# A change to a kernel

A Trainium2 kernel in Tile for eight cores. Each change is traced through the code before it is run; then its result is given, and at the end why.

## The inputs

From the reference program:

~~~python
D_MODEL = 2048
BATCH = 1
SEQ = 256
DEPTH = 1
POOL_WINDOWS = (2, 4, 8, 16)
POOL_GROUPS = 4
POOL_GROUP_DIM = D_MODEL // 16
POOL_WIDTH = POOL_GROUPS * POOL_GROUP_DIM
SB_HEAD_DIM = 128
SB_HEADS = D_MODEL // 256
SB_WIDTH = SB_HEADS * SB_HEAD_DIM
SB_BLOCK = 128
GLA_HEADS = 4
GLA_DK = D_MODEL // 16
GLA_DV = D_MODEL // 16
GLA_KEY_WIDTH = GLA_HEADS * GLA_DK
GLA_WIDTH = GLA_HEADS * GLA_DV
GLA_RANK = 16
GLA_TAU = 16.0
GLA_CHUNK = 64
N_BRANCH = 3
D_FF = ((8 * D_MODEL // 3 + 255) // 256) * 256
RMS_EPS = 1e-6
IN_WIDTHS = (POOL_WIDTH, SB_WIDTH, SB_WIDTH, SB_WIDTH,
             GLA_KEY_WIDTH, GLA_KEY_WIDTH, GLA_WIDTH, GLA_WIDTH, GLA_RANK,
             N_BRANCH * D_MODEL)
IN_COLS = POOL_WIDTH + 3 * SB_WIDTH + 2 * GLA_KEY_WIDTH + 2 * GLA_WIDTH + GLA_RANK + N_BRANCH * D_MODEL
kernel_name = "hybrid_pool_stickbreak_gla_gated"
_first_inputs = setup_float32
_narrow_inputs = setup_float32
~~~

The reference program's inputs, by name, type and shape, before any split over the cores:

~~~text
x: bfloat16 [1, 256, 2048]
c: bfloat16 [1, 2048]
w_ada: bfloat16 [1, 2048, 12288]
b_ada: bfloat16 [1, 12288]
g_norm1: bfloat16 [1, 2048]
w_in: bfloat16 [1, 2048, 11792]
w_pool: bfloat16 [1, 4, 128, 128]
pool_scale: bfloat16 [1, 4, 128]
sb_q_gain: bfloat16 [1, 128]
sb_k_gain: bfloat16 [1, 128]
gla_w_a2: bfloat16 [1, 16, 512]
gla_b_a2: bfloat16 [1, 512]
gla_out_gain: bfloat16 [1, 128]
w_br_pool: bfloat16 [1, 512, 2048]
w_br_sb: bfloat16 [1, 1024, 2048]
w_br_gla: bfloat16 [1, 512, 2048]
w_out: bfloat16 [1, 2048, 2048]
g_norm2: bfloat16 [1, 2048]
w_ff_gate: bfloat16 [1, 2048, 5632]
w_ff_up: bfloat16 [1, 2048, 5632]
w_ff_down: bfloat16 [1, 5632, 2048]
~~~

## The kernel

This version passes the check below. Parts that the changes do not touch are left out, as marked.

~~~python
import numpy as np
import ml_dtypes
from concourse import mybir, bass
import concourse.replica_groups as rg
BF = mybir.dt.bfloat16
F32 = mybir.dt.float32
U8 = mybir.dt.uint8
AF = mybir.ActivationFunctionType
OP = mybir.AluOpType
P = 128
D = 2048
KT = 16
FF = 704
EPS = 1e-6
LEVELS = (64, 32, 16, 8, 4, 2, 1)
RSP = float(P ** -0.5)
def input_shard_spec():
    return {}
def _consts():
    j = np.arange(P)[:, None]
    i = np.arange(P)[None, :]
    lower = (j > i).astype(np.uint8)
# ... lines 23 to 31 left out
    for g, w in enumerate((2, 4, 8, 16)):
        t = np.arange(256)[None, :]
        s = np.arange(256)[:, None]
        m = ((s <= t) & (s > t - w)) / np.minimum(t + 1, w) - (s == t)
        pool[g, :, :256] = m[:128]
# ... lines 37 to 41 left out
def kernel(tc, ins, outs):
# ... lines 43 to 46 left out
    pool_d = nc.inline_tensor(pool_np, name="pool_tab")
    par_d = nc.inline_tensor(par_np, name="par_tab")
    eye_d = nc.inline_tensor(np.eye(P, dtype=np.uint8), name="eye_tab")
    pid = nc.sync.partition_id()
    par = pid % 2
    pg = pid // 2
    vpid = nc.vector.partition_id()
    tpid = nc.tensor.partition_id()
    vpar, tpar = vpid % 2, tpid % 2
    hb, vhb, thb = (pid // 2) % 2, (vpid // 2) % 2, (tpid // 2) % 2
    w_in = ins["w_in"][0]
    w_ada = ins["w_ada"][0]
    x = ins["x"][0]
    last = []
    def after(a, b):
        tc.add_manual_dep(a.ins, b.ins.name,
                          mybir.DependencyInfo(mybir.DependencyClass.Sync, mybir.DependencyReason.DATA), reason="order")
    def wload(dst, src, depth=3, gate=None):
        i_ = nc.sync.dma_start(out=dst, in_=src)
        if gate is not None:
            after(i_, gate)
        elif len(last) >= depth:
            after(i_, last[-depth])
        last.append(i_)
        return i_
    def kload(dst, src, parts=2, gate=None):
        v = src.rearrange("(k p) c -> p k c", p=P)
        n = dst.shape[1] // parts
        for h in range(parts):
            wload(dst[:, h * n:(h + 1) * n, :], v[:, h * n:(h + 1) * n, :], gate=gate if h == 0 else None)
    with tc.sbuf_pool(name="w", bufs=1) as wp, tc.sbuf_pool(name="s", bufs=1) as sp, \
            tc.psum_pool(name="ps", bufs=8) as pp:
        def ps(name, shape=None, dt=F32):
            return pp.tile(shape or [P, 512], dt, name=name, tag="p", bufs=8)
        def w8(name, n=256):
            return wp.tile([P, KT, n], BF, name=name, tag="w8", bufs=6)
        stg = sp.tile([P, P], BF, name="stg")
        nc.vector.memset(stg[:], 0.0)
        eye8 = sp.tile([P, P], U8, name="eye8")
        spid = nc.scalar.partition_id()
        spar = spid % 2
        shb = (spid // 2) % 2
        nc.scalar.dma_start(out=eye8[:], in_=eye_d[:, :])
        nc.scalar.dma_start(out=stg[0:16, :], in_=ins["c"][0].rearrange("(k i) -> k i", i=P))
        wa_own = sp.tile([P, 2, 16], BF, name="wa_own")
        nc.scalar.dma_start(out=stg[32:33, :], in_=ins["sb_q_gain"][:, :])
        nc.scalar.dma_start(out=stg[33:34, :], in_=ins["sb_k_gain"][:, :])
        dmy = sp.tile([P, 1], F32, name="dmy")
        dmo = sp.tile([P, 1], F32, name="dmo")
        nc.vector.memset(dmy[:], 0.0)
        def preload(f):
            nc.scalar.activation(dmo[:], dmy[:], f)
        preload(AF.Tanh)
        gpid = nc.gpsimd.partition_id()
        gpar = gpid % 2
        nc.gpsimd.dma_start(out=stg[35:36, :], in_=ins["gla_out_gain"][:, :])
        nc.gpsimd.dma_start(out=stg[34:35, :], in_=ins["pool_scale"][0, bass.ds(gpid // 2, 1), :])
        nc.gpsimd.dma_start(out=wa_own[:], in_=w_in[bass.ds(gpid * 256, 256), 5632:5648].rearrange("(c p) a -> p c a", p=P))
        xt = []
        for t in range(2):
            xt_ = sp.tile([P, D], BF, name=f"x{t}", tag=f"e{t}")
            wload(xt_[:], x[t * P:(t + 1) * P, :])
            xt.append(xt_)
        bada = ins["b_ada"][0].rearrange("(j r c i) -> j r c i", j=6, r=8, c=2)
        nc.sync.dma_start(out=stg[16:28, :], in_=bada[:, bass.ds(pid, 1)].rearrange("j r c i -> j (r c) i"))
        nc.sync.dma_start(out=stg[28:30, :], in_=ins["g_norm1"][0, bass.ds(pid * 256, 256)].rearrange("(c i) -> c i", i=P))
        nc.sync.dma_start(out=stg[30:32, :], in_=ins["g_norm2"][0, bass.ds(pid * 256, 256)].rearrange("(c i) -> c i", i=P))
        wada = {}
        def load_ada(j):
            wada[j] = w8(f"wada{j}")
            kload(wada[j][:], w_ada[:, bass.ds(pid * 256 + j * D, 256)])
        load_ada(1)
        wada[0] = w8("wada0")
        wada0_src = w_ada[:, bass.ds(pid * 256, 256)].rearrange("(k p) c -> p k c", p=P)
        wload(wada[0][:, 0:12], wada0_src[:, 0:12])
        wload(wada[0][:, 12:16], wada0_src[:, 12:16])
        mod = sp.tile([P, 12], F32, name="mod")
        m1f = sp.tile([P, 20], F32, name="m1")
        m1 = m1f[:].bitcast(BF)
        m1rf = sp.tile([P, 8, 20], F32, name="m1r")
        m1r = m1rf[:].bitcast(BF)
        g4 = sp.tile([P, 4, 256], BF, name="g4")
        sg = sp.tile([P, 256], BF, name="sg")
        qk = sp.tile([P, 2, 256], F32, name="qk")
        snd = sp.tile([P, 256], F32, name="snd", tag="k1", bufs=2)
        vn = sp.tile([P, 2, 256], BF, name="vn")
        snv = sp.tile([P, 256], BF, name="snv")
        ys = [sp.tile([P, 256], BF, name=f"ys{i}") for i in range(2)]
        yr = [sp.tile([P, 8, 256], BF, name=f"yr{i}") for i in range(2)]
        ms = [sp.tile([P, 2, P], BF, name=f"ms{t}") for t in range(2)]
        mr = [sp.tile([P, 8, 2, P], BF, name=f"mr{t}") for t in range(2)]
        XW = (129, 130)
        xsf = [sp.tile([P, XW[t]], F32, name=f"xs{t}") for t in range(2)]
        xs = [b[:].bitcast(BF) for b in xsf]
        xrf = [sp.tile([P, 8, XW[t]], F32, name=f"xr{t}") for t in range(2)]
        xr = [b[:].bitcast(BF) for b in xrf]
        os_ = [sp.tile([P, 256], BF, name=f"os{t}") for t in range(2)]
        or_ = [mr[t][:].rearrange("p r c f -> p r (c f)") for t in range(2)]
        fr = [yr[t][:].rearrange("p r f -> p (r f)").rearrange("p (c r f) -> p c r f", c=2, r=8) for t in range(2)]
        wblk = {}
        def load_blk(name, off, width=P):
            if width == 256:
                wblk[name] = w8(name)
                kload(wblk[name][:], w_in[:, bass.ds(off, width)])
            else:
                wblk[name] = wp.tile([P, KT, width], BF, name=f"w_{name}", tag="w4", bufs=6)
                kload(wblk[name][:], w_in[:, bass.ds(off, width)])
        wA = w8("wA", 272)
        wA_src = w_in[:, bass.ds(pid // 4 * 256 + (1 - hb * par) * (hb * 1024 + par * 512 + 3584), 256)].rearrange("(k p) c -> p k c", p=P)
        wload(wA[:, 0:12, 0:256], wA_src[:, 0:12])
        cst8 = sp.tile([P, 17 * P], U8, name="cst8")
        pmat = sp.tile([P, 384], BF, name="pmat")
        parc = sp.tile([P, 2], F32, name="parc")
        wa2 = sp.tile([16, P], BF, name="wa2")
        ba2 = sp.tile([1, P], BF, name="ba2")
        wpool = sp.tile([P, P], BF, name="wpool")
        nc.sync.dma_start(out=wa2[:], in_=ins["gla_w_a2"][0][:, bass.ds(pg * 128, 128)])
        nc.sync.dma_start(out=ba2[:], in_=ins["gla_b_a2"][:, bass.ds(pg * 128, 128)])
        nc.sync.dma_start(out=parc[:], in_=par_d[bass.ds(pid, 1)].rearrange("g s t -> (g s) t"))
        wload(wA[:, 12:16, 0:256], wA_src[:, 12:16])
        gA = len(last) - 1
        wload(cst8[:], cst_d[:, :])
        load_blk("X", pg * 256 + par * 1024 + 512, 256)
        nc.sync.dma_start(out=wpool[:], in_=ins["w_pool"][0][bass.ds(pg, 1)].rearrange("g c d -> (g c) d"))
        nc.sync.dma_start(out=pmat[:], in_=pool_d[bass.ds(pg, 1)].rearrange("g s t -> (g s) t"))
        load_blk("C", pg * 128 + par * (pg * 128 - 2560) + 5120, 256)
        xo = sp.tile([P, 2, 256], BF, name="xo")
        for j in range(2):
            load_blk(f"G{j}", pid * 256 + (5648 + j * D), 256)
        ident = sp.tile([P, P], F32, name="ident")
        identb = sp.tile([P, P], BF, name="identb")
        nc.vector.tensor_copy(out=identb[:], in_=eye8[:])
        nc.vector.tensor_copy(out=ident[:], in_=eye8[:])
        ones = sp.tile([P, P], BF, name="ones")
        nc.vector.memset(ones[:], 1.0)
        mhalf = sp.tile([P, 2], F32, name="mhalf")
        nc.vector.memset(mhalf[:], -0.5)
        col = sp.tile([P, 40], F32, name="col")
        th = sp.tile([P, KT], F32, name="th")
        hc = sp.tile([P, KT], F32, name="hc")
        cT = sp.tile([P, KT], BF, name="cT")
        qgs = sp.tile([P, 1], F32, name="qgs")
        BAD, G1, G2, QG, KG, PSC, OG = 16, 28, 30, 32, 33, 34, 35
        def small():
            pst = ps("pst", [P, P], BF)
            nc.tensor.transpose(pst[:], stg[:], identb[:])
            nc.vector.tensor_copy(out=col[:], in_=pst[:, 0:40])
            nc.scalar.activation(th[:], col[:, 0:16], AF.Tanh, scale=0.5)
            nc.vector.tensor_scalar(out=hc[:], in0=col[:, 0:16], scalar1=0.5, scalar2=None, op0=OP.mult)
            nc.vector.scalar_tensor_tensor(out=cT[:], in0=th[:], scalar=1.0, in1=hc[:], op0=OP.add, op1=OP.mult)
            nc.vector.tensor_scalar(out=qgs[:], in0=col[:, QG:QG + 1], scalar1=RSP, scalar2=None, op0=OP.mult)
        def rsqrt_mean(buf):
            nc.gpsimd.tensor_tensor(out=buf, in0=buf, in1=mhalf[:, 0:buf.shape[-1]], op=OP.pow)
        def ada(j, dst=None):
            pm = [ps(f"pm{c}") for c in range(2)]
            for k in range(KT):
                for c in range(2):
                    nc.tensor.matmul(pm[c][:, 0:1], wada[j][:, k, c * P:(c + 1) * P], cT[:, k:k + 1],
                                     start=(k == 0), stop=(k == KT - 1))
            dst = mod[:, 2 * j:2 * j + 2] if dst is None else dst
            for c in range(2):
                i = BAD + 2 * j + c
                w_ = nc.vector.tensor_tensor(out=dst[:, c:c + 1], in0=pm[c][:, 0:1], in1=col[:, i:i + 1], op=OP.add)
            return w_
        shared = [m1rf[:], g4[:, 1:4], qk[:, 1], vn[:, 1]] + [b[:] for b in yr + mr + xrf]
        with tc.collective(replica_groups=[list(range(8))], shared_outs=shared, sems=17) as cc:
            sems = list(cc.sems)
            def bcast(dst, src, repeat=None, rearrange=None):
                s = sems.pop()
                inc = cc.remote_dma_broadcast_einops(dst, src, remote_sem=s, repeat=repeat, rearrange=rearrange)
                cc.wait_inc(s, inc, acquire=[dst])
            blks = [nc.cur_bb.bb]
            def swap(dst, *sends):
                s = sems.pop()
                for arm in tc.SwitchCoreId([mybir.EngineType.Pool], n=128):
                    for xor, to, src in sends:
                        peer = rg.get_cc_xor_peer_info(arm.logical, xor)
                        cc.remote_dma(to, src, remote_sem=s, pid=peer.peer_pid, routing_id=peer.peer_routing_id, dma_engine_mask=peer.peer_dma_mask)
                blks.append(nc.cur_bb.bb)
                cc.wait_inc(s, 16 * len(sends), acquire=[dst])
            ss = sp.tile([P, 2, 2], F32, name="ss")
            xns = [sp.tile([P, D], BF, name=f"xn{t}", tag=f"e{2 + t}") for t in range(2)]
            rs1 = sp.tile([P, 2], F32, name="rs1")
            xnT = sp.tile([P, KT, 256], BF, name="xnT")
            for t in range(2):
# ... lines 232 to 234 left out
                r_ = rs1[:, t:t + 1]
                nc.gpsimd.tensor_tensor(out=r_, in0=ss[:, t, 0:1], in1=ss[:, t, 1:2], op=OP.add)
                nc.gpsimd.tensor_scalar(out=r_, in0=r_, scalar1=1.0 / D, scalar2=EPS, op0=OP.mult, op1=OP.add)
                rsqrt_mean(r_)
            for t in range(2):
                nc.vector.tensor_scalar(out=xns[t][:], in0=xt[t][:], scalar1=rs1[:, t:t + 1], scalar2=None, op0=OP.mult)
            small()
            for t in range(2):
                nc.gpsimd.tensor_copy(out=xo[:, t, :], in_=xt[t][:, bass.ds(gpid * 256, 256)])
            for t in range(2):
                for q in range(2):
                    pt = ps("ptx", [P, 8, P], BF)
                    for i in range(8):
                        k = q * 8 + i
                        nc.tensor.transpose(pt[:, i, :], xns[t][:, k * P:(k + 1) * P], identb[:])
                    dst = xnT[:, q * 8:q * 8 + 8, t * P:(t + 1) * P]
                    if q == 0:
                        nc.scalar.copy(out=dst, in_=pt[:])
                    else:
                        nc.vector.tensor_copy(out=dst, in_=pt[:])
            ada(1)
            nc.vector.scalar_tensor_tensor(out=m1f[:, 0:2], in0=mod[:, 2:4], scalar=1.0, in1=col[:, G1:G1 + 2], op0=OP.add, op1=OP.mult)
            m1b = nc.vector.tensor_copy(out=m1[:, 8:40], in_=wa_own[:].rearrange("p c a -> p (c a)"))
            a0w = ada(0, m1f[:, 2:4])
            after(last[gA], a0w)
            bcast(m1rf[:], m1f[:], repeat="R p f -> S p R f")
            pwm = ps("pwm")
            for _ in range(7):
                nc.tensor.matmul(pwm[:], identb[:], xnT[:, 0:2, :].rearrange("p k t -> p (k t)"), start=True, stop=True)
            nc.gpsimd.tensor_copy(out=wA[:, :, 256:272].rearrange("p (r c) a -> p r c a", c=2), in_=m1r[:, :, 8:40].rearrange("p r (c a) -> p r c a", c=2))
            hT = sp.tile([P, KT, 256], BF, name="hT")
            who = "DADDADDADDADDADP"
            for k in range(KT):
                r, c = divmod(k, 2)
                sc, sh = m1rf[:, r, c:c + 1], m1rf[:, r, 2 + c:3 + c]
                if who[k] == "A":
                    nc.scalar.activation(hT[:, k, :], xnT[:, k, :], AF.Identity, scale=sc, bias=sh)
                else:
                    e_ = nc.vector if who[k] == "D" else nc.gpsimd
                    e_.tensor_scalar(out=hT[:, k, :], in0=xnT[:, k, :], scalar1=sc, scalar2=sh, op0=OP.mult, op1=OP.add)
            cst = sp.tile([P, 17 * P], BF, name="cst")
            nc.gpsimd.tensor_copy(out=cst[:, 0:9 * P], in_=cst8[:, 0:9 * P])
            preload(AF.Softplus)
            late = sp.tile([P, 2048], F32, name="late", tag="xnT")
            x1n = late[:, 768:1280].rearrange("p (t c) -> p t c", t=2)
            act = [late[:, t * 384:(t + 1) * 384].bitcast(BF).rearrange("p (m t) -> p m t", m=6) for t in range(2)]
            for t in range(2):
                nc.gpsimd.memset(act[t][64:P, 0, :], 0.0)
            v2 = sp.tile([P, 2], F32, name="v2")
            gah = sp.tile([P, 2], F32, name="gah")
            AW = (P, P + 1)
            sx2 = [sp.tile([P, 2, P], BF, name=f"sx2{t}") for t in range(2)]
            fs = [sp.tile([P, 2, 8, P], BF, name=f"fs{t}", tag=f"e{1 + 2 * t}") for t in range(2)]
            def projT(name, c, p_):
                for k in range(KT):
                    nc.tensor.matmul(p_[:, 0:256], wblk[name][:, k, c * P:(c + 1) * P], hT[:, k, :], start=(k == 0), stop=(k == KT - 1))
                    yield
# ... lines 292 to 306 left out
            def fill(n):
                for _ in range(n):
                    if next(queue, 1) == 1:
                        return
            def bc(ap, n):
                return ap.unsqueeze(1).to_broadcast([P, n, P])
            pA = [ps(f"pA{t}") for t in range(2)]
            for k in range(KT):
                for t in range(2):
                    nc.tensor.matmul(pA[t][:, 0:272], hT[:, k, t * P:(t + 1) * P], wA[:, k, :], start=(k == 0), stop=(k == KT - 1))
            lo = sp.tile([P, 2, 16], BF, name="lo")
            for t in range(2):
                nc.vector.tensor_copy(out=lo[:, t, :], in_=pA[t][:, 256:272])
            for t in range(2):
                nc.scalar.copy(out=g4[:, 0, t * P:(t + 1) * P], in_=pA[t][:, bass.ds(shb * P, P)])
            for t in range(2):
                nc.vector.tensor_copy(out=sg[:, t * P:(t + 1) * P], in_=pA[t][:, bass.ds((1 - vhb) * P, P)])
            pX1 = [ps(f"pX1{t}") for t in range(2)]
            fill(6)
            plo = ps("plo", [P, 256], BF)
            lowT = sp.tile([16, 256], BF, name="lowT")
# ... lines 328 to 330 left out
            swap(g4[:, 1:4], (1, g4[:, 1], g4[:, 0]), (2, g4[:, 2], sg[:]), (3, g4[:, 3], sg[:]))
            nc.gpsimd.tensor_copy(out=cst[:, 9 * P:], in_=cst8[:, 9 * P:])
            fill(5)
            pX = ps("pX")
            for t in range(2):
                o = pX[:, t * P:(t + 1) * P]
                nc.tensor.matmul(o, lowT[:, t * P:(t + 1) * P], wa2[:], start=True, stop=False)
                nc.tensor.matmul(o, ones[0:1, :], ba2[:], start=False, stop=True)
            gn = sp.tile([P, 256], BF, name="gn")
            nc.scalar.activation(gn[:], pX[:, 0:256], AF.Softplus, scale=-1.0)
            preload(AF.Exp)
            fill(21)
            for t in range(2):
                w_ = nc.vector.tensor_copy(out=snd[:, t * P:(t + 1) * P], in_=pX1[t][:, bass.ds((1 - vpar) * P, P)])
            for t in range(2):
                nc.scalar.copy(out=qk[:, 0, t * P:(t + 1) * P], in_=pX1[t][:, bass.ds(spar * P, P)])
            ssq = sp.tile([P, 4], F32, name="ssq")
            rqk = sp.tile([P, 4], F32, name="rqk")
            sqj = sp.tile([P, P], BF, name="sqj")
            def sumsq(b):
                for t in range(2):
                    nc.scalar.activation(sqj[:], qk[:, b, t * P:(t + 1) * P], AF.Square, accum_out=ssq[:, 2 * b + t:2 * b + t + 1])
                r_ = ssq[:, 2 * b:2 * b + 2]
                nc.gpsimd.tensor_scalar(out=r_, in0=r_, scalar1=1.0 / P, scalar2=EPS, op0=OP.mult, op1=OP.add)
                rsqrt_mean(r_)
            swap(qk[:, 1], (1, qk[:, 1], snd[:]))
            sumsq(0)
            sbm = sp.tile([P, 384], BF, name="sbm")
# ... lines 359 to 361 left out
            sbn = sp.tile([P, 384], F32, name="sbn")
            nc.gpsimd.tensor_scalar(out=sbn[:], in0=sbm[:], scalar1=-1.0, scalar2=30000.0, op0=OP.add, op1=OP.mult)
            E = sp.tile([P, 2, 8, P], BF, name="E", tag="e0")
            qe = sp.tile([P, 2, 8, P], BF, name="qe", tag="e1")
            ke = sp.tile([P, 2, 8, P], BF, name="ke", tag="e2")
            gt_ = sp.tile([P, D], BF, name="gt", tag="e3")
# ... lines 368 to 381 left out
            qkg = sp.tile([P, 512], BF, name="qkg")
# ... lines 383 to 392 left out
            qks = sp.tile([P, 2, 2, P], F32, name="qks")
# ... lines 394 to 402 left out
            qn = sp.tile([P, 256], F32, name="qn", tag="k2", bufs=2)
            kn = sp.tile([P, 256], F32, name="kn", tag="k2", bufs=2)
# ... lines 405 to 428 left out
            wl = wp.tile([P, KT, 896], BF, name="wl")
# ... lines 430 to 435 left out
            for i in range(6):
                t_ = wp.tile([P, D], BF, name=f"wd{i}", tag="w4", bufs=6)
# ... lines 438 to 443 left out
            thr = sp.tile([P, 256], F32, name="thr", tag="k3")
            nc.scalar.activation(thr[:].rearrange("p (t f) -> p t f", t=2), pC[:, :, 0:P], AF.Tanh, scale=0.5)
            preload(AF.Softplus)
            sr = sp.tile([P, 256], F32, name="sr")
# ... lines 448 to 452 left out
            sm = sp.tile([P, 2, 8, P], BF, name="sm", tag="e0")
# ... lines 454 to 469 left out
            spz = sp.tile([P, 384], F32, name="spz", tag="m15", bufs=2)
            lb = sp.tile([P, 384], F32, name="lb", tag="m15", bufs=2)
            lkm = sp.tile([P, 384], BF, name="lkm")
# ... lines 473 to 482 left out
            aw = sp.tile([P, 384], BF, name="aw")
            nc.scalar.activation(aw[:], lb[:], AF.Exp)
            scores(0)
            def uv(t):
                return g4[:, bass.ds(2 - 2 * thb, 1), t * P:(t + 1) * P].rearrange("p o f -> p (o f)")
# ... lines 488 to 490 left out
            plT = sp.tile([P, 256], BF, name="plT")
            nc.scalar.copy(out=plT[:], in_=pP[:, 0:256])
            sc2 = sp.tile([P, 2], F32, name="sc2")
# ... lines 494 to 498 left out
            sx = sp.tile([P, P], BF, name="sx")
# ... lines 500 to 502 left out
            def vnt(t):
                return vn[:, bass.ds(1 - tpar, 1), t * P:(t + 1) * P].rearrange("p o f -> p (o f)")
            nc.tensor.matmul(pY[:, 0:P], vnt(0), aw[:, 0:P], start=True, stop=True)
            nc.tensor.matmul(pY[:, P:256], vnt(0), aw[:, P:256], start=True, stop=False)
            nc.tensor.matmul(pY[:, P:256], vnt(1), aw[:, 256:384], start=False, stop=True)
            nc.scalar.copy(out=ys[0][:], in_=pY[:, 0:256])
            bcast(yr[0][:], ys[0][:], repeat="R p f -> S p R f")
            pP2 = ps("pP2")
            nc.tensor.matmul(pP2[:, 0:256], wpool[:], plT[:], start=True, stop=True)
            yp = sp.tile([P, 256], F32, name="yp", tag="k3")
            nc.vector.tensor_scalar(out=yp[:], in0=pP2[:, 0:256], scalar1=sc2[:, 0:1], scalar2=None, op0=OP.mult)
            fill(8)
            pO = ps("pO")
            for t in range(2):
                dst = pO[:, t * P:(t + 1) * P]
                for l in range(8):
                    nc.tensor.matmul(dst, sm[:, t, l, :], uv(t), start=(l == 0), stop=(l == 7 and t == 0))
                if t == 1:
                    nc.tensor.matmul(dst, sx[:], uv(0), start=False, stop=True)
            sso = sp.tile([P, 2], F32, name="sso")
            for t in range(2):
                nc.scalar.activation(sqj[:], pO[:, t * P:(t + 1) * P], AF.Square, scale=RSP, accum_out=sso[:, t:t + 1])
            nc.gpsimd.tensor_scalar(out=sso[:], in0=sso[:], scalar1=1.0 / P, scalar2=EPS, op0=OP.mult, op1=OP.add)
            rsqrt_mean(sso[:])
            yn = sp.tile([P, 256], BF, name="yn")
            for t in range(2):
                ts_ = slice(t * P, (t + 1) * P)
                nc.vector.scalar_tensor_tensor(out=yn[:, ts_], in0=pO[:, ts_], scalar=sso[:, t:t + 1], in1=sr[:, ts_], op0=OP.mult, op1=OP.mult)
            fill(20)
            pyT = ps("pyT", [P, 256], BF)
            for t in range(2):
                nc.tensor.transpose(pyT[:, t * P:(t + 1) * P], yn[:, t * P:(t + 1) * P], identb[:])
            w_ = nc.vector.scalar_tensor_tensor(out=ys[1][:], in0=pyT[:], scalar=sc2[:, 1:2], in1=yp[:], op0=OP.mult, op1=OP.add)
            after(last[gates[0]], w_)
            bcast(yr[1][:], ys[1][:], repeat="R p f -> S p R f")
            fill(1000)
            pto = ps("pto", [P, 2, 256], BF)
# ... lines 540 to 542 left out
            xx = sp.tile([P, 4, 256], F32, name="xx", tag="e0")
            xoT, x1T = xx[:, 0:2], xx[:, 2:4]
            nc.vector.tensor_copy(out=xoT, in_=pto[:])
            def br(t):
                tok = slice(t * P, (t + 1) * P)
                for c in range(2):
                    pb = ps("pb")
                    cs = slice(c * P, (c + 1) * P)
                    srcs = ((1, [(r, r, 0) for r in range(8)]), (0, [(12 + g, 2 * g + 1, 1) for g in range(4)]),
                            (2, [(8 + g, 2 * g, 1) for g in range(4)]))
                    for b, lst in srcs:
                        for n, (wk, r, j) in enumerate(lst):
                            nc.tensor.matmul(pb[:, b * P:(b + 1) * P], wbr[:, wk, cs], yr[j][:, r, tok], start=(n == 0), stop=(n == len(lst) - 1))
                    mg = sp.tile([P, 3, P], BF, name="mg", tag="m15", bufs=2)
                    nc.vector.scalar_tensor_tensor(out=mg[:], in0=gt[:, c, :, tok], scalar=1.0, in1=pb[:, 0:384].rearrange("p (b t) -> p b t", b=3),
                                                   op0=OP.add, op1=OP.mult)
                    nc.vector.tensor_tensor(out=mg[:, 0], in0=mg[:, 0], in1=mg[:, 1], op=OP.add)
                    w_ = nc.vector.tensor_tensor(out=ms[t][:, c, :], in0=mg[:, 0], in1=mg[:, 2], op=OP.add)
                after(last[gates[1 + t]], w_)
                bcast(mr[t][:], ms[t][:], repeat="R p c f -> S p R c f")
            def wo(t, c):
                tok = slice(t * P, (t + 1) * P)
                aw_ = AW[t]
                po = ps("po")
                for k in range(KT):
                    r, cc_ = divmod(k, 2)
                    nc.tensor.matmul(po[:, 0:P], wout[:, k, c * P:(c + 1) * P], mr[t][:, r, cc_, :], start=(k == 0), stop=(k == KT - 1))
                nc.vector.scalar_tensor_tensor(out=x1T[:, c, tok], in0=po[:, 0:P], scalar=gah[:, c:c + 1], in1=xoT[:, c, tok], op0=OP.mult, op1=OP.add)
                nc.scalar.activation(sx2[t][:, c], x1T[:, c, tok], AF.Square)
                nc.vector.tensor_scalar(out=xs[t][:, c * aw_:c * aw_ + P], in0=x1T[:, c, tok], scalar1=v2[:, c:c + 1], scalar2=None, op0=OP.mult)
            def wo_send(t):
                aw_ = AW[t]
                pq = ps("pq")
                for c in range(2):
                    nc.tensor.matmul(pq[:, 0:1], sx2[t][:, c, :], ones[:, 0:1], start=(c == 0), stop=(c == 1))
                w_ = nc.vector.tensor_copy(out=xsf[t][:, aw_:aw_ + 1], in_=pq[:, 0:1])
                after(last[gates[3 + t]], w_)
                bcast(xrf[t][:], xsf[t][:], repeat="R p f -> S p R f")
            def warm(n):
                pw = ps("pw")
                for _ in range(n):
                    nc.tensor.matmul(pw[:, 0:256], identb[:], identb[:].unsqueeze(1).to_broadcast([P, 2, P]), start=True, stop=True)
            br(0)
            br(1)
            ada(4)
            nc.vector.scalar_tensor_tensor(out=v2[:], in0=mod[:, 8:10], scalar=1.0, in1=col[:, G2:G2 + 2], op0=OP.add, op1=OP.mult)
            ada(2)
            nc.vector.tensor_scalar(out=gah[:], in0=mod[:, 4:6], scalar1=0.5, scalar2=None, op0=OP.mult)
            warm(5)
            wo(0, 0)
            wo(0, 1)
# ... lines 594 to 604 left out
            def col_src(src):
                cb = sp.tile([P, P], F32, name="cb", bufs=2)
                nc.vector.tensor_copy(out=cb[:], in_=src.to_broadcast([P, P]))
                return cb
            def col_out(dst, cb):
                pc = ps("pc")
                nc.tensor.matmul(pc[:, 0:P], cb[:], ident[:], start=True, stop=True)
                nc.vector.tensor_copy(out=dst, in_=pc[:, 0:P])
            def col_bcast(dst, src):
                col_out(dst, col_src(src))
            shc = sp.tile([P, 2, 6], F32, name="shc")
            rsb = [late[:, 1536 + t * P:1664 + t * P] for t in range(2)]
            def rs2(t):
                s8 = sp.tile([P, 1], F32, name="s8", bufs=2)
                nc.vector.reduce_sum(out=s8[:], in_=xrf[t][:, :, AW[t]:AW[t] + 1].rearrange("p r o -> p (r o)"), axis=mybir.AxisListType.X)
                nc.gpsimd.tensor_scalar(out=s8[:], in0=s8[:], scalar1=1.0 / D, scalar2=EPS, op0=OP.mult, op1=OP.add)
                rsqrt_mean(s8[:])
                return s8
            def ffmm(t, lhs):
                p_ = ps("pf")
                for k in range(KT):
                    r, c = divmod(k, 2)
                    nc.tensor.matmul(p_[:, 0:AW[t]], lhs(k), xr[t][:, r, c * AW[t]:(c + 1) * AW[t]], start=(k == 0), stop=(k == KT - 1))
                return p_
            SLt = sp.tile([P, 2048], F32, name="SLt", tag="hT")
            SL = [SLt[:, t * 768:(t + 1) * 768].rearrange("p (m t) -> p m t", m=6) for t in range(2)]
            def gate_mm(t, j):
                if j < 2:
                    return ffmm(t, lambda k: wg[:, k, j * P:j * P + P])
                return ffmm(t, lambda k: wl[:, k, (j - 2) * P:(j - 1) * P])
            def gate_post(t, j, p_):
                n = 64 if j == 5 else P
                if t == 1 and j > 1:
                    nc.vector.tensor_copy(out=shc[:, 0, j:j + 1], in_=p_[:, P:P + 1])
                tg = sp.tile([P, P], F32, name="tg", bufs=3)
                nc.vector.tensor_tensor(out=tg[0:n], in0=p_[0:n, 0:P], in1=rsb[t][0:n, :], op=OP.mult)
                nc.scalar.activation(SL[t][64:P, j, :], tg[0:64], AF.Silu, bias=shc[0:64, 0, j:j + 1])
                if n == P:
                    nc.scalar.activation(SL[t][0:64, j + 1, :], tg[64:P], AF.Silu, bias=shc[64:P, 0, j:j + 1])
            def up_mm(t, m):
                if m < 4:
                    return ffmm(t, lambda k: wl[:, k, 384 + m * P:512 + m * P])
                return ffmm(t, lambda k: wu[:, k, (m - 4) * P:(m - 3) * P])
            def up_post(t, m, p_):
                a0 = 64 if m == 0 else 0
                if t == 1 and m:
                    nc.vector.tensor_copy(out=shc[:, 1, m:m + 1], in_=p_[:, P:P + 1])
                sh = shc[a0:P, 1, m:m + 1] if m else shc[a0:P, 0, 5:6]
                tu = sp.tile([P, P], F32, name="tu", bufs=5)
                nc.vector.tensor_tensor(out=tu[a0:P], in0=p_[a0:P, 0:P], in1=rsb[t][a0:P, :], op=OP.mult)
                nc.vector.scalar_tensor_tensor(out=act[t][0:P - a0, m, :], in0=tu[a0:P], scalar=sh, in1=SL[t][a0:P, m, :], op0=OP.add, op1=OP.mult)
            def down(t, c, mid=None):
                for q in range(2):
                    last_ = q == 1 and (t, c) == (0, 1)
                    pds = [ps("pd") for _ in range(2 if last_ else 1)]
                    for i in range(4):
                        s = 4 * q + i
                        pd = pds[i // 2 if last_ else 0]
                        for m in range(6):
                            nc.tensor.matmul(pd[:, i * P:(i + 1) * P], wd[m][:, s * 256 + c * P:s * 256 + c * P + P], act[t][:, m, :],
                                             start=(m == 0), stop=(m == 5))
                    if q == 0 and mid:
                        mid()
                    dst = fs[t][:, c, 4 * q:4 * q + 4, :].rearrange("p s t -> p (s t)")
                    if last_:
                        for h in range(2):
                            w_ = nc.scalar.copy(out=dst[:, h * 256:(h + 1) * 256], in_=pds[h][:, h * 256:(h + 1) * 256])
                    elif q:
                        w_ = nc.scalar.copy(out=dst, in_=pd[:])
                    else:
                        nc.vector.tensor_copy(out=dst, in_=pd[:])
                bcast(fr[t][:, c], fs[t][:, c], rearrange="R p S c -> S p R c")
                return w_
            dga = sp.tile([P, 2, P], BF, name="dga")
            fsum = sp.tile([P, 2, P], BF, name="fsum")
            def fin1():
                pf = ps("pfin")
                for c in range(2):
                    nc.tensor.matmul(pf[:, c * P:(c + 1) * P], fsum[:, c, :], dga[:, c, :], start=True, stop=True)
                nc.vector.tensor_tensor(out=os_[1][:], in0=pf[:, 0:256], in1=x1n[:, 1, :], op=OP.add)
                bcast(or_[1], os_[1][:], repeat="R p f -> S p R f")
            def fin0():
                pf = ps("pfin")
                for c in range(2):
                    if c == 1:
                        warm(12)
                    for r in range(8):
                        nc.tensor.matmul(pf[:, c * P:(c + 1) * P], fr[0][:, c, r, :], dga[:, c, :], start=(r == 0), stop=(r == 7))
                    cs = slice(c * P, (c + 1) * P)
                    nc.vector.tensor_tensor(out=os_[0][:, cs], in0=pf[:, cs], in1=x1n[:, 0, cs], op=OP.add)
                for h in range(2):
                    q = slice(h * 64, h * 64 + 64)
                    bcast(or_[0][q], os_[0][q], repeat="R p f -> S p R f")
            def store(t):
                st = []
                for h in range(2 - t):
                    q = slice(h * 64, h * 64 + 64) if t == 0 else slice(0, P)
                    st.append(nc.sync.dma_start(out=out[t * P + q.start:t * P + q.stop, :], in_=or_[t][q].rearrange("p r c -> p (r c)")))
                return st
            p0 = [gate_mm(0, j) for j in range(2)]
# ... lines 705 to 713 left out
            for j in range(2):
                gate_post(1, j, p1[j])
            pg_ = {(t, j): ps("pf") for j in (2, 3, 4) for t in range(2)}
            for q in range(4):
                for j in (2, 3, 4):
# ... lines 719 to 726 left out
            for t in range(2):
                nc.vector.tensor_copy(out=x1n[:, t, :], in_=px1[t][:, 0:256])
            pu = {(t, j): ps("pf") for j in (5, 6) for t in range(2)}
            for q in range(4):
                for j in (5, 6):
# ... lines 732 to 741 left out
            for m in range(2, 6):
                for t in (1, 0):
                    up_post(t, m, up_mm(t, m))
            down(1, 0)
            ada(5)
            for c in range(2):
                nc.vector.tensor_scalar(out=dga[:, c, :], in0=identb[:], scalar1=mod[:, 10 + c:11 + c], scalar2=None, op0=OP.mult)
            down(1, 1)
            down(0, 0)
            for c in range(2):
                with nc.allow_low_precision("sum of eight bf16 partials, rounded once"):
                    nc.vector.reduce_sum(out=fsum[:, c, :], in_=fr[1][:, c].rearrange("p r t -> p t r"), axis=mybir.AxisListType.X)
            lastw = down(0, 1, fin1)
            after(store(1)[0], lastw)
            fin0()
            store(0)
        kinds = {"InstTensorLoad", "InstMemset", "InstMatmult", "InstActivation", "InstTensorTensor", "InstTensorScalarPtr", "InstTensorCopy", "InstTensorReduce",
                 "InstRemoteDMABroadcastHostgenTriggerAnt"}
        for bb in blks:
            prev = {}
            for i_ in list(bb.instructions):
# ... lines 763 to 765 left out
                if e_ in prev:
                    tc.add_manual_dep(i_, prev[e_], mybir.DependencyInfo(mybir.DependencyClass.NoSync, mybir.DependencyReason.DATA), reason="order")
                prev[e_] = i_.name
~~~

## The check

Each version is built for the chip and then run in the instruction-level simulator with its race detector on. The run must end, and the outputs must be finite and agree with the reference within bounds. A version can fail by a data race, a semaphore race, a deadlock, NaN or inf, wrong values, a read of memory that it has not written, or a refusal by the build. The simulator fills memory that was never written with NaN and refuses most reads of bytes that still belong to an earlier tile. Tile gives a tile its slot at its first write; tiles of one tag take their slots in the order in which the code first writes them, while other ready work may be reordered; a deadlock over slots is found when the kernel is built.

## Change 1, to the kernel above

~~~diff
--- before.py
+++ after.py
@@ -50,10 +50,7 @@
     pid = nc.sync.partition_id()
     par = pid % 2
     pg = pid // 2
-    vpid = nc.vector.partition_id()
-    tpid = nc.tensor.partition_id()
-    vpar, tpar = vpid % 2, tpid % 2
-    hb, vhb, thb = (pid // 2) % 2, (vpid // 2) % 2, (tpid // 2) % 2
+    hb = (pid // 2) % 2
     w_in = ins["w_in"][0]
     w_ada = ins["w_ada"][0]
     x = ins["x"][0]
@@ -80,25 +77,30 @@
             return pp.tile(shape or [P, 512], dt, name=name, tag="p", bufs=8)
         def w8(name, n=256):
             return wp.tile([P, KT, n], BF, name=name, tag="w8", bufs=6)
-        stg = sp.tile([P, P], BF, name="stg")
-        nc.vector.memset(stg[:], 0.0)
-        eye8 = sp.tile([P, P], U8, name="eye8")
-        spid = nc.scalar.partition_id()
-        spar = spid % 2
-        shb = (spid // 2) % 2
-        nc.scalar.dma_start(out=eye8[:], in_=eye_d[:, :])
-        nc.scalar.dma_start(out=stg[0:16, :], in_=ins["c"][0].rearrange("(k i) -> k i", i=P))
-        wa_own = sp.tile([P, 2, 16], BF, name="wa_own")
-        nc.scalar.dma_start(out=stg[32:33, :], in_=ins["sb_q_gain"][:, :])
-        nc.scalar.dma_start(out=stg[33:34, :], in_=ins["sb_k_gain"][:, :])
         dmy = sp.tile([P, 1], F32, name="dmy")
         dmo = sp.tile([P, 1], F32, name="dmo")
         nc.vector.memset(dmy[:], 0.0)
         def preload(f):
             nc.scalar.activation(dmo[:], dmy[:], f)
         preload(AF.Tanh)
+        stg = sp.tile([P, P], BF, name="stg")
+        nc.vector.memset(stg[:], 0.0)
+        eye8 = sp.tile([P, P], U8, name="eye8")
+        nc.scalar.dma_start(out=eye8[:], in_=eye_d[:, :])
+        nc.scalar.dma_start(out=stg[0:16, :], in_=ins["c"][0].rearrange("(k i) -> k i", i=P))
+        nc.scalar.dma_start(out=stg[32:33, :], in_=ins["sb_q_gain"][:, :])
+        nc.scalar.dma_start(out=stg[33:34, :], in_=ins["sb_k_gain"][:, :])
+        ones = sp.tile([P, P], BF, name="ones")
+        nc.vector.memset(ones[:], 1.0)
+        mhalf = sp.tile([P, 2], F32, name="mhalf")
+        nc.vector.memset(mhalf[:], -0.5)
+        spid = nc.scalar.partition_id()
+        vpid = nc.vector.partition_id()
+        tpid = nc.tensor.partition_id()
         gpid = nc.gpsimd.partition_id()
-        gpar = gpid % 2
+        vpar, tpar, spar, gpar = vpid % 2, tpid % 2, spid % 2, gpid % 2
+        vhb, thb, shb = (vpid // 2) % 2, (tpid // 2) % 2, (spid // 2) % 2
+        wa_own = sp.tile([P, 2, 16], BF, name="wa_own")
         nc.gpsimd.dma_start(out=stg[35:36, :], in_=ins["gla_out_gain"][:, :])
         nc.gpsimd.dma_start(out=stg[34:35, :], in_=ins["pool_scale"][0, bass.ds(gpid // 2, 1), :])
         nc.gpsimd.dma_start(out=wa_own[:], in_=w_in[bass.ds(gpid * 256, 256), 5632:5648].rearrange("(c p) a -> p c a", p=P))
@@ -153,7 +155,7 @@
                 kload(wblk[name][:], w_in[:, bass.ds(off, width)])
         wA = w8("wA", 272)
         wA_src = w_in[:, bass.ds(pid // 4 * 256 + (1 - hb * par) * (hb * 1024 + par * 512 + 3584), 256)].rearrange("(k p) c -> p k c", p=P)
-        wload(wA[:, 0:12, 0:256], wA_src[:, 0:12])
+        wload(wA[:, 0:8, 0:256], wA_src[:, 0:8])
         cst8 = sp.tile([P, 17 * P], U8, name="cst8")
         pmat = sp.tile([P, 384], BF, name="pmat")
         parc = sp.tile([P, 2], F32, name="parc")
@@ -163,7 +165,7 @@
         nc.sync.dma_start(out=wa2[:], in_=ins["gla_w_a2"][0][:, bass.ds(pg * 128, 128)])
         nc.sync.dma_start(out=ba2[:], in_=ins["gla_b_a2"][:, bass.ds(pg * 128, 128)])
         nc.sync.dma_start(out=parc[:], in_=par_d[bass.ds(pid, 1)].rearrange("g s t -> (g s) t"))
-        wload(wA[:, 12:16, 0:256], wA_src[:, 12:16])
+        wload(wA[:, 8:16, 0:256], wA_src[:, 8:16])
         gA = len(last) - 1
         wload(cst8[:], cst_d[:, :])
         load_blk("X", pg * 256 + par * 1024 + 512, 256)
@@ -177,10 +179,6 @@
         identb = sp.tile([P, P], BF, name="identb")
         nc.vector.tensor_copy(out=identb[:], in_=eye8[:])
         nc.vector.tensor_copy(out=ident[:], in_=eye8[:])
-        ones = sp.tile([P, P], BF, name="ones")
-        nc.vector.memset(ones[:], 1.0)
-        mhalf = sp.tile([P, 2], F32, name="mhalf")
-        nc.vector.memset(mhalf[:], -0.5)
         col = sp.tile([P, 40], F32, name="col")
         th = sp.tile([P, KT], F32, name="th")
         hc = sp.tile([P, KT], F32, name="hc")
@@ -209,7 +207,7 @@
                 w_ = nc.vector.tensor_tensor(out=dst[:, c:c + 1], in0=pm[c][:, 0:1], in1=col[:, i:i + 1], op=OP.add)
             return w_
         shared = [m1rf[:], g4[:, 1:4], qk[:, 1], vn[:, 1]] + [b[:] for b in yr + mr + xrf]
-        with tc.collective(replica_groups=[list(range(8))], shared_outs=shared, sems=17) as cc:
+        with tc.collective(replica_groups=[list(range(8))], shared_outs=shared, sems=18) as cc:
             sems = list(cc.sems)
             def bcast(dst, src, repeat=None, rearrange=None):
                 s = sems.pop()
@@ -277,7 +275,8 @@
             preload(AF.Softplus)
             late = sp.tile([P, 2048], F32, name="late", tag="xnT")
             x1n = late[:, 768:1280].rearrange("p (t c) -> p t c", t=2)
-            act = [late[:, t * 384:(t + 1) * 384].bitcast(BF).rearrange("p (m t) -> p m t", m=6) for t in range(2)]
+            act = [sp.tile([P, 6, P], BF, name="act0", tag="e2"),
+                   late[:, 0:384].bitcast(BF).rearrange("p (m t) -> p m t", m=6)]
             for t in range(2):
                 nc.gpsimd.memset(act[t][64:P, 0, :], 0.0)
             v2 = sp.tile([P, 2], F32, name="v2")
@@ -653,27 +652,30 @@
                 tu = sp.tile([P, P], F32, name="tu", bufs=5)
                 nc.vector.tensor_tensor(out=tu[a0:P], in0=p_[a0:P, 0:P], in1=rsb[t][a0:P, :], op=OP.mult)
                 nc.vector.scalar_tensor_tensor(out=act[t][0:P - a0, m, :], in0=tu[a0:P], scalar=sh, in1=SL[t][a0:P, m, :], op0=OP.add, op1=OP.mult)
-            def down(t, c, mid=None):
-                for q in range(2):
-                    last_ = q == 1 and (t, c) == (0, 1)
-                    pds = [ps("pd") for _ in range(2 if last_ else 1)]
-                    for i in range(4):
-                        s = 4 * q + i
-                        pd = pds[i // 2 if last_ else 0]
-                        for m in range(6):
-                            nc.tensor.matmul(pd[:, i * P:(i + 1) * P], wd[m][:, s * 256 + c * P:s * 256 + c * P + P], act[t][:, m, :],
-                                             start=(m == 0), stop=(m == 5))
-                    if q == 0 and mid:
-                        mid()
-                    dst = fs[t][:, c, 4 * q:4 * q + 4, :].rearrange("p s t -> p (s t)")
-                    if last_:
-                        for h in range(2):
-                            w_ = nc.scalar.copy(out=dst[:, h * 256:(h + 1) * 256], in_=pds[h][:, h * 256:(h + 1) * 256])
-                    elif q:
-                        w_ = nc.scalar.copy(out=dst, in_=pd[:])
-                    else:
-                        nc.vector.tensor_copy(out=dst, in_=pd[:])
-                bcast(fr[t][:, c], fs[t][:, c], rearrange="R p S c -> S p R c")
+            def down(t, c, mid=None, parts=1):
+                n = P // parts
+                for h in range(parts):
+                    tok = slice(h * n, (h + 1) * n)
+                    for q in range(2):
+                        split = 2 if q == 1 and h == 1 else 1
+                        pds = [ps("pd") for _ in range(split)]
+                        for i in range(4):
+                            s = 4 * q + i
+                            pd = pds[i * split // 4]
+                            for m in range(6):
+                                nc.tensor.matmul(pd[:, i * n:(i + 1) * n], wd[m][:, s * 256 + c * P:s * 256 + c * P + P], act[t][:, m, tok],
+                                                 start=(m == 0), stop=(m == 5))
+                        if h == 0 and q == 0 and mid:
+                            mid()
+                        for e in range(split):
+                            g = 4 // split
+                            dst = fs[t][:, c, 4 * q + e * g:4 * q + e * g + g, tok]
+                            src = pds[e][:, e * g * n:(e + 1) * g * n].rearrange("p (s t) -> p s t", s=g)
+                            if q:
+                                w_ = nc.scalar.copy(out=dst, in_=src)
+                            else:
+                                nc.vector.tensor_copy(out=dst, in_=src)
+                    bcast(fr[t][:, c, :, tok], fs[t][:, c, :, tok], rearrange="R p S c -> S p R c")
                 return w_
             dga = sp.tile([P, 2, P], BF, name="dga")
             fsum = sp.tile([P, 2, P], BF, name="fsum")
@@ -684,17 +686,22 @@
                 nc.vector.tensor_tensor(out=os_[1][:], in0=pf[:, 0:256], in1=x1n[:, 1, :], op=OP.add)
                 bcast(or_[1], os_[1][:], repeat="R p f -> S p R f")
             def fin0():
-                pf = ps("pfin")
-                for c in range(2):
-                    if c == 1:
-                        warm(12)
-                    for r in range(8):
-                        nc.tensor.matmul(pf[:, c * P:(c + 1) * P], fr[0][:, c, r, :], dga[:, c, :], start=(r == 0), stop=(r == 7))
-                    cs = slice(c * P, (c + 1) * P)
-                    nc.vector.tensor_tensor(out=os_[0][:, cs], in0=pf[:, cs], in1=x1n[:, 0, cs], op=OP.add)
-                for h in range(2):
+                pf = [ps("pfin") for _ in range(3)]
+                def send(h):
                     q = slice(h * 64, h * 64 + 64)
+                    nc.vector.tensor_tensor(out=os_[0][q, P:256], in0=pf[1 + h][q, 0:P], in1=x1n[q, 0, P:256], op=OP.add)
                     bcast(or_[0][q], os_[0][q], repeat="R p f -> S p R f")
+                for r in range(8):
+                    nc.tensor.matmul(pf[0][:, 0:P], fr[0][:, 0, r, :], dga[:, 0, :], start=(r == 0), stop=(r == 7))
+                nc.vector.tensor_tensor(out=os_[0][:, 0:P], in0=pf[0][:, 0:P], in1=x1n[:, 0, 0:P], op=OP.add)
+                warm(5)
+                for r in range(8):
+                    nc.tensor.matmul(pf[1][0:64, 0:P], fr[0][:, 1, r, 0:64], dga[:, 1, :], start=(r == 0), stop=(r == 7))
+                send(0)
+                warm(3)
+                for r in range(8):
+                    nc.tensor.matmul(pf[2][:, 0:P], fr[0][:, 1, r, :], dga[:, 1, :], start=(r == 0), stop=(r == 7))
+                send(1)
             def store(t):
                 st = []
                 for h in range(2 - t):
@@ -751,7 +758,7 @@
             for c in range(2):
                 with nc.allow_low_precision("sum of eight bf16 partials, rounded once"):
                     nc.vector.reduce_sum(out=fsum[:, c, :], in_=fr[1][:, c].rearrange("p r t -> p t r"), axis=mybir.AxisListType.X)
-            lastw = down(0, 1, fin1)
+            lastw = down(0, 1, fin1, 2)
             after(store(1)[0], lastw)
             fin0()
             store(0)
~~~

### Trace

1. The diff, hunk by hunk.
 - Head: `vpid`, `tpid`, `vpar`, `tpar`, `vhb`, `thb` move down; `hb` stays.
 - Preamble: `preload(AF.Tanh)`, `stg`, `eye8`, `ones`, `mhalf`, `wa_own` and the engine ids are reordered.
 - `wA`: the two loads split at k=8, not k=12.
 - Old `ones`/`mhalf` lines are removed.
 - `sems=17` becomes `sems=18`.
 - `act`: `act[0]` becomes a tile `act0` of `tag="e2"`, [P, 6, P] BF; `act[1]` moves to `late[:, 0:384]`.
 - `down`: gains `parts`, halves the tokens, splits one PSUM evacuation, broadcasts per half.
 - `fin0`: three PSUM tiles, per-half sums, fewer warm matmuls.
 - Call: `down(0, 1, fin1, 2)`.

2. Names moved. Do any reads come before the new definitions? `vpar`, `tpar`, `vhb`, `thb`, `shb` are printed in use only from the `pA` copies on. `gpid` is defined before the `pool_scale` DMA. `hb` is still ready for `wA_src`. `preload` uses `dmy`, memset one line earlier. `stg` is memset before its DMAs, and the gpsimd DMAs into rows 34 and 35 follow it in code. `ones` and `mhalf` are written before `small()` and `rsqrt_mean`. Closed.

3. `wA`. Loads cover k 0 to 7 and 8 to 15, columns 0:256; columns 256:272 still come from the gpsimd copy of `m1r`. `gA = len(last) - 1` still names the second load, so `after(last[gA], a0w)` keeps its meaning. Closed by `wload(wA[:, 8:16, 0:256], ...)`.

4. Semaphores. One `pop` per `bcast` or `swap`: `m1` 1, `g4` 1, `qk` 1, `yr` 2, `mr` 2, `xr` 2, old `fr` 4, `or_[1]` 1, `or_[0]` 2. That is 16. `vn[:, 1]` is a shared output and its exchange must lie in the left-out lines, which makes the old 17. `down(0, 1, fin1, 2)` broadcasts twice, adding one: 18. Agrees with `sems=18`.

5. `act0` and tag `e2`. The pool is `tc.sbuf_pool(name="s", bufs=1)`, and no `e2` tile passes its own `bufs`, so `e2` has one slot. Its printed users: `xn0` (`tag=f"e{2 + t}"`, t=0), `act0`, and `ke` (`tag="ke"` aside, its tag is `e2`). `fs` takes `e1` and `e3` (`tag=f"e{1 + 2 * t}"`), so it is not involved. Space is no issue: `xn0` is 2048 × 2 = 4096 bytes, `ke` 2 × 8 × 128 × 2 = 4096, `act0` 6 × 128 × 2 = 1536.

6. In which order are these three first written? A tile takes its slot at its first write.
 - `xn0`: first written in the printed lines by `nc.vector.tensor_scalar(out=xns[t][:], ...)`; last printed read is its transposes into `ptx`.
 - `act0`: first written by `nc.gpsimd.memset(act[t][64:P, 0, :], 0.0)` with t=0, directly after the `late` lines and before the `pA` matmuls.
 - `ke`: created only after `sbn`, far below the memset, so any write of it is later in code.
 So the order is `xn0`, `act0`, `ke`. `act0` gets the slot once the transposes finish; nothing holds that up.

7. When does `act0` give the slot back? Only after all its accessors. They are the memset, the writes in `up_post(0, m, ...)` for m 0 to 5, and the reads `act[t][:, m, tok]` in `down(0, 0)` and `down(0, 1, fin1, 2)`. The last are the second-half matmuls of `down(0, 1)`, nearly the end of the kernel. `ke` cannot take `e2` before these finish.

8. Can those accessors finish without `ke`? The body that fills `ke` is left out, but its place is among the GLA tables `E`, `qe`, `ke`, `gt_`, sized [P, 2, 8, P] over the eight `LEVELS` slots. `sm`, also [P, 2, 8, P], feeds `nc.tensor.matmul(dst, sm[:, t, l, :], uv(t), ...)` into `pO`. `pO` gives `yn`, then `ys[1]`, then the broadcast to `yr[1]`; `br` reads it, giving `ms`, `mr`, `wo`, `xs`, `xr`; `ffmm` reads `xr`; `gate_post` then writes `SL`, and `up_post` reads it and writes `act[0]`. Thus, if the scores in `sm` come from `ke`, `act0`'s later accesses depend on `ke`, and `ke` depends on `act0`'s release: a cycle.

9. Could it escape if `sm` did not use `ke`? Even then the `NoSync` edges that the kernel adds at its end keep each engine's instructions of the listed `kinds` in code order within a block of `blks`. The instruction that writes `ke` is ahead in code of the `up_post` and `down` work. Scheduling might move independent ready work past it, but data consumers of `ke` stay behind it. `ke` as a key-side factor with no path to the output would be pointless in a kernel that passes. The exact formula is unseen; the dependence through the scores is the only purpose printed for such a tile.

10. Did the old code avoid this? There `act[0]` was a view of `late`, of `tag="xnT"`. `late` follows `xnT` in that tag, and the printed users show no third tile, so an early memset held nothing that a middle tile needs. The move to `e2`, with `ke` between the memset and the use, creates the conflict. `act[1]` remains in `late` at 0:384, clear of `x1n` at 768:1280 and `rsb` at 1536:1792. Only `act0` is at fault.

11. `down` with `parts=2`: n = 64. h=0, q=0: `pds` has one tile, columns 0:256, `mid()` runs after these matmuls. h=0, q=1: `split` 1. h=1, q=1: `split` 2, i = 0,1 go to `pds[0]` at 0:128 and i = 2,3 to `pds[1]` at 128:256; with g=2, `src` for e=1 is `pds[1][:, 128:256]`, which matches. For `parts=1`, h is 0, so `split` is 1 and columns reach 512, one bank. Each column group writes disjoint columns and completes its m loop before the next opens. Closed.

12. `fin0`. `pf[1][0:64, 0:P]` is written from 64 stationary columns, and `send(0)` reads exactly rows 0:64. `send(1)` reads `pf[2]` rows 64:128, of 128 written. Each VectorE add takes one PSUM input and `x1n` from SBUF at the same start partition. The three `pfin` tiles and `pw` rotate over eight banks. `os_[0][:, 0:P]` is written before both sends. Closed.

13. Weighing. Steps 2 to 4, 11 and 12 close. Step 6 onward leaves one fault: the early memset makes `act0` occupy the single `e2` slot before `ke`, and its release lies behind work that needs `ke`. It depends on no timing and no data, and slot allocation precedes any simulation. The forecast is a deadlock over slots, found when the kernel is built; the remaining doubt is the unprinted writes of `ke`.

Verdict before the run: it deadlocks (chance of passing: 4 in 100).

### Result

The version deadlocked.

~~~text
concourse.bass_interp.DeadlockException: Deadlock detected!
Tile ke_1013 (needed by I-1052, InstTensorTensor from kernel.py::386) is waiting for a slot of tag 'e2' of pool 's' (bufs=1); all of that tag's slots are held by act0_380.
If the tiles on a line above must be live at the same time, raise bufs= for their tag or give some of them another tag.
Core 0, ins I-1076, InstTensorScalarPtr from kernel.py::396 deadlocked waiting for instruction I-1052, InstTensorTensor from kernel.py::386 to start in instruction I-1076
Core 0, ins I-1077, InstTensorScalarPtr from kernel.py::396 deadlocked waiting for instruction I-1076, InstTensorScalarPtr from kernel.py::396 to start in instruction I-1077
Core 0, ins I-1078, InstTensorScalarPtr from kernel.py::396 deadlocked waiting for instruction I-1077, InstTensorScalarPtr from kernel.py::396 to start in instruction I-1078
Core 0, ins I-1090, InstMatmult from kernel.py::401 deadlocked waiting for instruction I-1076, InstTensorScalarPtr from kernel.py::396 to complete in instruction I-1090
Core 0, ins I-1091, InstMatmult from kernel.py::401 deadlocked waiting for instruction I-1077, InstTensorScalarPtr from kernel.py::396 to complete in instruction I-1091
Core 0, ins I-1091, InstMatmult from kernel.py::401 deadlocked waiting for instruction I-1090, InstMatmult from kernel.py::401 to start in instruction I-1091
Core 0, ins I-1094, InstTensorScalarPtr from kernel.py::404 deadlocked waiting for instruction I-1091, InstMatmult from kernel.py::401 to complete in instruction I-1094
Core 0, ins I-1094, InstTensorScalarPtr from kernel.py::404 deadlocked waiting for instruction I-1090, InstMatmult from kernel.py::401 to complete in instruction I-1094
Core 0, ins I-1094, InstTensorScalarPtr from concourse/k
~~~

## Trying a fix

Steps 5 to 8 found it: ke_1013, needed by I-1052 at kernel.py::386, waits for the one e2 slot, held by act0_380. The printed message is cut. Only the memset of act[0] must move, to after ke's uses; act[1] in late has no such conflict.

~~~diff
--- before.py
+++ after.py
@@ -278,6 +278,5 @@
             act = [sp.tile([P, 6, P], BF, name="act0", tag="e2"),
                    late[:, 0:384].bitcast(BF).rearrange("p (m t) -> p m t", m=6)]
-            for t in range(2):
-                nc.gpsimd.memset(act[t][64:P, 0, :], 0.0)
+            nc.gpsimd.memset(act[1][64:P, 0, :], 0.0)
             v2 = sp.tile([P, 2], F32, name="v2")
             gah = sp.tile([P, 2], F32, name="gah")
@@ -709,4 +708,5 @@
                     st.append(nc.sync.dma_start(out=out[t * P + q.start:t * P + q.stop, :], in_=or_[t][q].rearrange("p r c -> p (r c)")))
                 return st
+            nc.gpsimd.memset(act[0][64:P, 0, :], 0.0)
             p0 = [gate_mm(0, j) for j in range(2)]
             col_bcast(rsb[0], rs2(0)[:])
~~~

The order of first writes in e2 becomes xn0, ke, act0, and each tile's release no longer needs a later one. The memset still precedes every up_post and down, so rows 64:P of m=0 are zero when read. Space stays the same. Remaining risks are a left-out e2 tile and a fault of the halved broadcasts or fin0 that the deadlock hid; the semaphore count of 18 agrees with the printed calls plus the likely vn exchange. Chance of passing: 88 in 100.

The patched version passed the check.

The pass confirms that the moved memset cures the fault for the check, and the left-out lines hold no further `e2` conflict; the version was not run on a chip. Its price is that `act[0]` is cleared late: the memset now waits for the last use of `ke`. "Only the memset of act[0] must move" is too strong: a free slot under another tag would also do. The `vn` exchange in the count was a guess at left-out lines.

## Why change 1 failed

Tile gives a slot at the first write and frees it after the tile's last access, and tiles of one tag are first written in code order. That is Tile's slot rule, and the build applies it while it orders the instructions. Before the change `act[0]` was a view of `late`, tag `xnT`, so its early memset took nothing from `ke`. After the change that memset gives `act0` the one `e2` slot ahead of `ke`, and `act0` cannot give it back before its own last reads, which lie behind work that needs `ke`.

On a chip. The build stops while the instructions are being ordered, so no program exists and nothing reaches a chip.

The trace in hindsight. The forecast was right, by the right cause. Steps 5 to 8 decided it.

Step 5 is false where it says "`ke` (`tag="ke"` aside, its tag is `e2`)": the code has only `name="ke", tag="e2"`. Step 8 is false in two details: `LEVELS` has seven entries, not eight, and `gt_` is `[P, D]`, not [P, 2, 8, P]. Step 10 is loose where it says that `act[1]` remains at 0:384: it stays in `late`, but moves there from 384:768. None of these touches the cause.

Step 8 rested on left-out lines for the path from `ke` through `scores`. Step 9 is false where it calls that purpose printed: no printed line reads `ke`. The message shows multiply and matmul work waiting behind the write of `ke`; its printed part does not follow the chain to `act0`'s last reader. The pass of the patched version, which changes only where `act[0]` is cleared, bears the cycle out. Step 4 inferred the exchange into `vn[:, 1]` from left-out lines; the patched version keeps `sems=18` and passes.

To carry over. When a view becomes a tile of its own in a shared tag, find its first write, often an early memset, and check that, while the new tile holds its slot, another slot of the tag can come free for every other tile that must be first written between it and the new tile's last access.
